# A change to a kernel

A Trainium2 kernel in raw Bass. Each change is traced through the code before it is run; then its result is given, and at the end why.

## The inputs

From the reference program:

~~~python
D_MODEL = 1024
BATCH = 1
SEQ = 256
DEPTH = 1
ATT_HEADS = 16
ATT_KV_HEADS = 2
ATT_HEAD_DIM = 64
WINDOW = 128
ROPE_DIM = ATT_HEAD_DIM // 4
ROPE_THETA = 500000.0
ML_HEADS = 8
ML_QK_DIM = 64
ML_V_DIM = 128
ML_CHUNK = 64
GATE_CAP = 15.0
PEER_HEADS = 8
PEER_KEY_DIM = 128
N_KEYS = 128
N_EXPERTS = N_KEYS * N_KEYS
PEER_TOPK = 16
PEER_TOKEN_BLOCK = 128
EPS = 1e-6
ATT_Q_W = ATT_HEADS * ATT_HEAD_DIM
ATT_KV_W = ATT_KV_HEADS * ATT_HEAD_DIM
ML_QK_W = ML_HEADS * ML_QK_DIM
ML_V_W = ML_HEADS * ML_V_DIM
IN_SPLITS = (ATT_Q_W, ATT_KV_W, ATT_KV_W, ML_QK_W, ML_QK_W, ML_V_W, ML_HEADS, ML_HEADS, ML_V_W, D_MODEL, D_MODEL)
IN_WIDTH = ATT_Q_W + 2 * ATT_KV_W + 2 * ML_QK_W + 2 * ML_V_W + 2 * ML_HEADS + 2 * D_MODEL
SB_HEADS = 8
SB_HEAD_DIM = 64
SB_WIDTH = SB_HEADS * SB_HEAD_DIM
Q_BLOCK = 128
HG_HEADS = 4
HG_KEY_DIM = 128
HG_VAL_DIM = 128
HG_KEY_WIDTH = HG_HEADS * HG_KEY_DIM
HG_WIDTH = HG_HEADS * HG_VAL_DIM
HG_CHUNK = 64
MIX_WIDTH = SB_WIDTH + HG_WIDTH
def setup_inputs(seed=0):
    out = dict(first_inputs(seed))
    for name, value in second_inputs(seed + 1).items():
        if name != "x":
            out[name + "_2"] = value
    return out
def setup_inputs(seed=0):
    import zlib
    import numpy as np
    out = dict(_drawn_inputs(seed))
    spreads = {}
    factors = {'ml_i_bias': 8.0,
     'q_norm_gain': 6.15,
     'k_norm_gain': 6.124,
     'attn_sinks': 28.399,
     'ml_out_norm_gain': 3.222,
     'norm1_g_2': 4.511,
     'q_norm_g_2': 25.824,
     'k_norm_g_2': 27.954,
     'lb_table_2': 3.214,
     'hg_norm_g_2': 8.0,
     'norm2_g_2': 13.508}
    for name, (base, spread) in spreads.items():
        noise = np.random.default_rng([zlib.crc32(name.encode()), seed]).standard_normal(out[name].shape)
        drawn = base * np.exp(spread * noise) if base else spread * noise
        out[name] = __import__('jax').numpy.asarray(drawn.astype(out[name].dtype))
    for name, factor in factors.items():
        out[name] = (out[name] * factor).astype(out[name].dtype)
    return out
~~~

## The kernel

This version passes the check below. Parts that the changes do not touch are left out, as marked.

~~~python
from contextlib import ExitStack
import numpy as np
import concourse.bass as bass
from concourse import mybir
F32 = mybir.dt.float32
R32 = mybir.dt.float32r
U32 = mybir.dt.uint32
I32 = mybir.dt.int32
ALU = mybir.AluOpType
ACT = mybir.ActivationFunctionType
AX = mybir.AxisListType.X
P = 128
S = 256
NB = S // P
# ... lines 15 to 18 left out
AH, AKV, AD = 16, 2, 64
ROPE = AD // 4
RH = ROPE // 2
ROPE_THETA = 500000.0
MH, MQ, MV = 8, 64, 128
# ... lines 24 to 28 left out
AK0 = AQ0 + AH * AD
AV0 = AK0 + AKV * AD
MQ0 = AV0 + AKV * AD
# ... lines 32 to 42 left out
ATT_GROUPS = ((0, 0, 8), (0, 8, 8), (1, 0, 4), (1, 4, 4), (1, 8, 4), (1, 12, 4))
NATT = len(ATT_GROUPS)
PROBS = 8 * (P + 1)
ABANK = (3, 0, 1, 2)
SCORES = (4, 6, 4, 4, 4, 4, 4, 4)
# ... lines 48 to 53 stand in the diff
SQUARE_BANK = (1, 6)
XBANK = (6, 7, 3, 2)
SBANK = (3, 1, 2, 0)
OUT2_BANK = ((3, 1), (2, 7))
SBW = SH * SD
# ... lines 59 to 61 left out
CW = 512
LB = 3
# ... lines 64 to 73 left out
KEPT_ORDER = (("hf", "hq", "hv"), ("hv", "hf", "hq"))
# ... lines 75 to 79 left out
HALF = CW // 2
# ... lines 81 to 89 left out
def inv_freq():
    return (np.float32(ROPE_THETA) ** (-np.arange(0, ROPE, 2, dtype=np.float32) / np.float32(ROPE))).astype(np.float32)
def build(nc, a, out):
    ctx = ExitStack()
    with ctx:
# ... lines 95 to 97 left out
        def sem(name):
            if name not in made:
                made[name] = ctx.enter_context(nc.semaphore(name))
            return made[name]
# ... lines 102 to 117 left out
        ps = ctx.enter_context(nc.psum_tensor("ps", [P, 8, 512], F32))
# ... lines 119 to 141 left out
        turn = kept_flat[:, 2944:3072].rearrange("p (w q b r) -> p w q b r", w=4, q=2, b=NB)
# ... lines 143 to 155 left out
        p1 = one.take(NB, AH * AD + 2 * AKV * AD + 2 * MH)
# ... lines 157 to 160 left out
        mo = one.take(NB, MH * MV)
# ... lines 162 to 183 left out
        sq = Area(at_gates).take(NB * HALF)
        rt = Area(at_gates + 512).take(4, NB, 4, RH)
# ... lines 186 to 281 left out
        ang = sb("ang", [P, 4, NB, RH])
        cs = sb("cs", [P, 2, NB, RH])
        posf = sb("posf", [P, NB])
        hst = sb("hst", [P, 3, 8])
# ... lines 286 to 310 left out
            return w.rearrange("(t p) n -> p t n", p=P)
        w1 = wview(a["w_in"])
        chunks = []
        halves = []
        def add_split(name, *views):
# ... lines 316 to 322 stand in the diff
                return
            add_split(name, *[w[:, :, c0 + g * HALF:c0 + (g + 1) * HALF] for g in range(2)])
        add_split("kv", w1[:, :, AK0:MQ0])
        for nm, c0, c1 in (("aq", AQ0, AK0), ("mq", MQ0, MK0), ("mk", MK0, MV0), ("mv", MV0, MI0), ("mo", MO0, GA0), ("gates", GA0, W1N)):
            for c in range(c0, c1, CW):
                add_columns(nm, w1, c)
        NW1 = len(chunks)
        WIDE1 = len([nm for nm, _ in chunks if nm in WIDE])
        for nm in ("w_branch_attn", "w_branch_mlstm", "w_out"):
            for c in range(2):
                add_columns(nm, wview(a[nm]), c * CW)
# ... lines 334 to 336 left out
        NQUERY = len(chunks)
        for c in range(2):
            add_columns("query", v, c * CW)
        NPEER = len(chunks)
        w2 = wview(a["w_in_2"])
        w2_order = (("qk", 0), ("qk", 1), ("v", 2), ("hg", 6), ("g2", 9), ("g2", 10), ("g2", 7), ("g2", 8))
        for nm, c in w2_order:
            add_columns(nm, w2, c * CW)
        N2 = len(chunks)
        WIDE2 = len([nm for nm, _ in chunks[NPEER:N2] if nm in WIDE])
        v = wview(a["w_branch_2"])
        for nm, t in (("branch_hg", KU), ("branch_sb", 0)):
            add_split(nm, *[v[:, t:t + KU, g * CW:(g + 1) * CW] for g in range(2)])
        NOUT = len(chunks)
        v = wview(a["w_out_2"])
        for c in range(2):
            add_columns("out_2", v, c * CW)
        NFFN = len(chunks)
# ... lines 355 to 365 left out
        ffn_chunk = [n for n in range(NFFN, len(chunks)) if chunks[n][0] == "gate_up"]
        unit = {half: 2 * u for u, half in enumerate(half for half in halves if chunks[half[0]][0] != "query")}
        ffn_halves = [half for half in halves if half[0] >= NFFN]
        down_half = [half for half in ffn_halves if chunks[half[0]][0] == "down"]
        ffn_unit = [unit[n, 0] for n in ffn_chunk]
        FLAT = ("down", "branch_sb", "branch_hg") + WIDE
        early = unit[NPEER, 0] // 2 % 2
# ... lines 373 to 375 left out
        kept_q = [rows_w[:, i, :].rearrange("p (t c) -> p t c", c=HALF) for i in (5 - early, 7 - early)]
        RAW_SLOTS = [q for q, (where, i) in enumerate(PLACES) if where == "ring" and i < 4]
        SPLIT_SLOTS = [q for q, (where, i) in enumerate(PLACES) if where == "ring" and i >= 4]
        assert len(PLACES) == NS
        XN_SLOT = PLACES.index(("xn", 0))
        loads = {}
        per_slot = {}
        for n, (nm, views) in enumerate(chunks):
# ... lines 384 to 389 stand in the diff
            half = ring[:, n % SLOTS, :, :].rearrange("p t c -> p (t c)")
            if n == 0:
                return half[:, 0:KT * (HALF + 2 * MH)].rearrange("p (t c) -> p t c", c=HALF + 2 * MH)
            half = half[:, g * KT * HALF:(g + 1) * KT * HALF]
            return half.rearrange("p (t c) -> p t c", c=HALF)
        def split_units(n, g):
            cols = HALF if chunks[n][0] in FLAT else chunks[n][1][g].shape[2] + (2 * MH if n == 0 else 0)
            return [(unit[n, g] + v, slice(v * KU, (v + 1) * KU), cols) for v in range(2)]
        THIRD, LAST = unit[NQUERY - 1, 0], unit[NQUERY - 1, 1]
# ... lines 399 to 406 left out
        def upper_parts(act, n, g, first=0, last=2):
            for u, t, cols in split_units(n, g)[first:last]:
                if n == 0 and t.start == 0:
                    act.wait_ge(sem("unit_loaded"), 16)
                else:
                    act.wait_ge(slot_sem(n, g), loads[n, g])
                if n == 0 and t.start == 0:
                    act.wait_ge(sem("gate_cols"), 16)
                if LAST <= u < LAST + 2:
                    act.wait_ge(sem("unit_used"), u - 5)
                elif u >= 4 and not THIRD <= u < LAST:
                    act.wait_ge(sem("unit_used"), u - 3)
                act.activation(hi_of(n, u)[:, t, 0:cols], raw_half(n, g)[:, t, 0:cols], ACT.Copy).then_inc(sem("hi_ready"), 1)
        def lower_parts(pool, n, g, first=0, last=2):
            for u, t, cols in split_units(n, g)[first:last]:
                pool.wait_ge(sem("hi_ready"), u + 1)
                pool.tensor_tensor(lo_of(n, u)[:, t, 0:cols], raw_half(n, g)[:, t, 0:cols], hi_of(n, u)[:, t, 0:cols].bitcast(F32),
                                   ALU.subtract).then_inc(sem("lo_ready"), 1)
        def halves_of(first, last):
            return [(n, g) for n in range(first, last) for g in range(len(chunks[n][1]))]
        halves1 = halves_of(0, NPEER)
        N1H = len(halves_of(0, NW1))
        NQK = len(halves_of(0, 3))
# ... lines 430 to 432 left out
        after1 = [[] for _ in halves1]
# ... lines 434 to 460 left out
        def _(sp):
            for b in range(NB):
                sp.dma_start(xres[:, b, :], a["x"][b * P:(b + 1) * P, :]).then_inc(sem(f"x_loaded{b}"), 16)
            for n, (nm, views) in enumerate(chunks):
# ... lines 465 to 469 left out
                if n == NO1:
                    sp.wait_ge(sem("in_turned"), TURNED_HM + 4)
                    sp.dma_start(n2row, a["n2row"]).then_inc(sem("sk_loaded"), 16)
                    sp.dma_start(kept_w[1], w2[:, :, 3 * CW:4 * CW]).then_inc(sem("kept_loaded"), 16)
# ... lines 474 to 477 left out
                for g, v in enumerate(views):
                    m = n - SLOTS
                    if m >= 0 and chunks[m][0] != "query":
                        for half in ((g,) if len(chunks[m][1]) == 2 else (0,)):
                            sp.wait_ge(sem("lo_ready"), unit[m, half] + 2)
                    if nm == "down":
                        to = raw_half(n, g).rearrange("p (r t) c -> p r (t c)", r=2)
                    elif nm in FLAT:
                        to = raw_half(n, g).rearrange("p t c -> p (t c)").rearrange("p (t c) -> p t c", c=CW)
                    else:
                        to = raw_half(n, g)[:, :, 0:v.shape[2]]
                    if n == 0:
                        m = v.shape[1] // 2
                        sp.dma_start(to[:, 0:m, :], v[:, 0:m, :]).then_inc(sem("unit_loaded"), 16)
                        to, v = to[:, m:, :], v[:, m:, :]
                    if (n, g) == (NPEER + 1, 1):
                        sp.wait_ge(sem("x3_ready"), 2)
                    if (n, g) == (NQUERY + 1, 1):
                        sp.wait_ge(sem("unit_used"), unit[NO1, 1] + 2)
                        for e in range(2):
                            sp.dma_start(kept_q[e], w2[:, :, 5 * CW + e * HALF:5 * CW + (e + 1) * HALF]).then_inc(sem("kept_loaded"), 16)
                    sp.dma_start(to, v).then_inc(slot_sem(n, g), 16)
                    if (n, g) == (NQUERY, 0):
                        sp.wait_ge(sem("unit_used"), unit[NO1 - 1, 1] + 2)
                        sp.dma_start(kept_w[2], w2[:, :, 4 * CW:5 * CW]).then_inc(sem("kept_loaded"), 16)
# ... lines 503 to 515 left out
            def link(ins):
                step[0] += 1
                ins.then_inc(sem("pool_step"), 1)
                pool.wait_ge(sem("pool_step"), step[0])
# ... lines 520 to 584 left out
                        pool.wait_ge(sem("unit_used"), LAST)
                    elif p == 1:
                        pool.wait_ge(sem("unit_used"), LAST + 2)
# ... lines 588 to 601 left out
        def _(pe):
            n_half = [0]
            def begin_half(evac, first, apart=0):
                h = n_half[0]
                if h - first >= LB + apart:
                    pe.wait_ge(sem(evac), h - first - LB + 1 - apart)
                elif h - first >= LB:
                    pe.wait_ge(sem("qk_left"), h - first - LB + 1)
                n_half[0] += 1
                return ps[:, (h - first + (2 if apart else 0)) % LB, :]
            def split_half(n, g, tok, bank, x_hi=hT_hi, x_lo=hT_lo, mixed=None, fresh=None):
                for u, ts, cols in split_units(n, g):
                    pe.wait_ge(sem("lo_ready"), u + 1)
                    hi, lo = hi_of(n, u), lo_of(n, u)
                    for t in range(ts.start, ts.stop):
                        if mixed is not None and t % 2 == 0:
                            pe.wait_ge(sem("mixed"), mixed + t // 2 + 1)
                        if fresh is not None:
                            pe.wait_ge(sem("in_low"), fresh + max(t + 1, 2))
                        for j in range(2):
                            js = slice(j * P, (j + 1) * P)
                            if tok:
                                to = bank[:, j * cols:(j + 1) * cols] if n else ps[:, 2 + j, 0:cols]
                                x_h, x_l = x_hi[:, t, js], x_lo[:, t, js]
                                parts = ((x_h, hi[:, t, 0:cols]), (x_h, lo[:, t, 0:cols]), (x_l, hi[:, t, 0:cols]))
                            else:
                                to = bank[:, j * S:(j + 1) * S]
                                parts = ((hi[:, t, js], x_hi[:, t, :]), (hi[:, t, js], x_lo[:, t, :]), (lo[:, t, js], x_hi[:, t, :]))
                            for e, (still, moving) in enumerate(parts):
                                ins = pe.matmul(to, still, moving, start=(t == 0 and (j == 0 or n == 0) and e == 0), stop=(t == KT - 1 and e == 2),
# ... lines 632 to 638 stand in the diff
                        pe.wait_ge(sem("in_low"), fresh)
                    hi, lo = [w[:, u // 2 % 2].rearrange("p a c -> p (a c)").rearrange("p (t c) -> p t c", c=CW) for w in (w_hi, w_lo)]
# ... lines 641 to 647 stand in the diff
                                pe.wait_ge(sem("in_low"), fresh + t + 1)
                            x_h, x_l = hT_hi[:, t, js], hT_lo[:, t, js]
                            for e, (still, moving) in enumerate(((x_h, hi[:, i, :]), (x_h, lo[:, i, :]), (x_l, hi[:, i, :]))):
                                ins = pe.matmul(banks[j], still, moving, start=(t == 0 and e == 0), stop=(t == KT - 1 and e == 2), skip_group_check=True)
                        if j == 0 and t == KT - 1:
                            ins.then_inc(sem("block_done"), 1)
                    ins.then_inc(sem("unit_used"), 1)
# ... lines 655 to 666 left out
            def turn_qk(b):
                pe.wait_ge(sem("qk_left"), NQK)
# ... lines 669 to 672 left out
                for j in range(10):
                    src = p1[:, b, j * P:(j + 1) * P] if j < 8 else kd[:, b, (j - 8) * P:(j - 7) * P]
                    ins = pe.transpose(ps[:, 4 + j // 4, (j % 4) * P:(j % 4 + 1) * P], src, ident[:])
                ins.then_inc(sem("qk_turned"), 1)
            def attend(k):
                if k >= 3:
# ... lines 679 to 682 left out
                    for i in range(2):
                        for kb in range(b + 1):
                            v = p1[:, kb, AV0 + h0 // 8 * AD:AV0 + (h0 // 8 + 1) * AD]
                            moving = pt[:, 4 * kb + i:4 * kb + 4:2, :] if b else pt[:, i::2, :]
                            ins = pe.matmul(ps[i * AD:(i + 1) * AD, 3, 0:n * AD], v, moving, start=(kb == 0), stop=(kb == b))
# ... lines 688 to 699 left out
                if k < NATT:
# ... lines 701 to 707 left out
                    for i in range(n):
                        h = h0 + i
                        r = slice((h % 2) * AD, (h % 2 + 1) * AD)
                        ins = pe.matmul(ps[:, 4 + i % 2, (i // 2) * nk:(i // 2 + 1) * nk], qT[r, h // 2, b * P:(b + 1) * P],
                                        kT[r, h // (AH // AKV), 0:nk], start=True, stop=True)
                    ins.then_inc(sem("scores"), 1)
            def gate_rows(_):
                pe.wait_ge(sem("gates_tok"), 1)
                pe.wait_ge(sem("qk_left"), 1)
# ... lines 717 to 721 left out
            def spread(part):
                if part == 0:
                    pe.wait_ge(sem("sel_ready"), 1)
                    pe.wait_ge(sem("rows_gates"), 1)
                else:
                    pe.wait_ge(sem("rows_ready"), 1)
                    for b in range(NB):
                        for k, r in enumerate((3, 5)):
# ... lines 730 to 735 stand in the diff
                    ins.then_inc(sem("m_spread"), 1)
            def memory(j):
                if j >= 1:
                    w = MV + 1
                    for g in (2 * j - 2, 2 * j - 1):
# ... lines 741 to 749 left out
                if j < MH // 2:
# ... lines 751 to 755 left out
                    for i in range(2):
                        r = slice(i * MQ, (i + 1) * MQ)
# ... lines 758 to 770 left out
                for t in (2 * i, 2 * i + 1):
                    for b in range(NB):
                        ins = pe.transpose(ps[:, 4 + i, (t % 2) * S + b * P:(t % 2) * S + (b + 1) * P], xres[:, b, t * P:(t + 1) * P], ident[:])
                ins.then_inc(sem("in_turned"), 1)
            idle_products(4)
# ... lines 776 to 787 stand in the diff
                        pe.wait_ge(sem("p1_evac"), N1H + k - 3 - NQK)
                    else:
                        pe.wait_ge(sem("att_split"), NATT)
                    split_half(n, g, False, ps[:, ABANK[k], :], attT_hi, attT_lo)
                for what, k in after1[i]:
                    do[what](k)
            for k, (n, g) in enumerate(halves_of(NML, NO1)):
                split_half(n, g, False, ps[:, 4 + k, :], hmT_hi, hmT_lo, fresh=None if k else LOW_HM)
            def out_block(g, b, first, last):
                n = NQUERY - 1
                hi, lo = hi_of(n, unit[n, g]), lo_of(n, unit[n, g])
                to = ps[:, OUT_BANK[b][g], 0:HALF]
                bs = slice(b * P, (b + 1) * P)
                for t in range(first, last):
                    if b == 0 and t % KU == 0:
                        pe.wait_ge(sem("lo_ready"), unit[n, g] + t // KU + 1)
                    x_h, x_l = mixT_hi[:, t, bs], mixT_lo[:, t, bs]
                    for e, (still, moving) in enumerate(((x_h, hi[:, t, :]), (x_h, lo[:, t, :]), (x_l, hi[:, t, :]))):
                        ins = pe.matmul(to, still, moving, start=(t == 0 and e == 0), stop=(t == KT - 1 and e == 2), skip_group_check=True)
                    if b and t % KU == KU - 1:
                        ins.then_inc(sem("unit_used"), 1)
# ... lines 809 to 815 left out
            def key_scores(r):
# ... lines 817 to 820 left out
                for h in range(0 if r else 1, PR):
                    for p in range(2):
                        half = slice(p * (P // 2), (p + 1) * (P // 2))
# ... lines 824 to 826 left out
            def first_scores(_):
                pe.wait_ge(sem("sk_loaded"), 32)
                pe.wait_ge(sem("q_evac"), 1)
                for p in range(2):
                    half = slice(p * (P // 2), (p + 1) * (P // 2))
# ... lines 832 to 909 left out
            def kept_step(b, i):
                nm, t = KEPT_ORDER[b][i // KT], i % KT
# ... lines 912 to 1044 left out
            for v, (x_hi, x_lo) in enumerate(((ohgT_hi, ohgT_lo), (osbT_hi, osbT_lo))):
# ... lines 1046 to 1048 left out
                for g in range(2):
                    for u, _, _ in split_units(N2 + v, g):
                        pe.wait_ge(sem("lo_ready"), u + 1)
                        hi, lo = [w[:, u // 2 % 2].rearrange("p a c -> p (a c)").rearrange("p (t c) -> p t c", c=CW) for w in (w_hi, w_lo)]
                        for j in range(4):
                            to = ps[:, SBANK[2 * g + j // 2] if v else 4 + 2 * g + j // 2, (j % 2) * S:(j % 2 + 1) * S]
# ... lines 1055 to 1059 left out
                        ins.then_inc(sem("unit_used"), 1)
# ... lines 1061 to 1081 left out
                    ins.then_inc(sem("unit_used"), 1)
# ... lines 1083 to 1102 left out
                        ins.then_inc(sem("unit_used"), done)
# ... lines 1104 to 1135 left out
                    ins.then_inc(sem("unit_used"), 1)
# ... lines 1137 to 1150 left out
        def _(act):
            step = [0]
            def link(ins):
                step[0] += 1
                ins.then_inc(sem("act_step"), 1)
                act.wait_ge(sem("act_step"), step[0])
            act.dma_start(raw_half(0, 0)[:, :, HALF:HALF + 2 * MH], w1[:, :, MI0:MO0]).then_inc(sem("gate_cols"), 16)
# ... lines 1158 to 1162 left out
            for b in range(NB):
                act.wait_ge(sem(f"x_loaded{b}"), 16)
                link(act.activation(xn1[:, b, :], xres[:, b, :], ACT.Square, accum_out=ss[:, b:b + 1]))
# ... lines 1166 to 1171 left out
            upper_parts(act, 0, 0, 0, 1)
            act.wait_ge(sem("gain_loaded"), 16)
            upper_x1(0)
            upper_parts(act, 0, 0, 1)
            upper_x1(KU)
            upper_parts(act, *halves1[1])
# ... lines 1178 to 1182 left out
            seen = [chunks[n][0] for n in range(N2)]
            blocks = [0]
            OUT_BLOCKS = 2
            def wide_bank(n, b, apart):
                if b == 0:
                    blocks[0] += 1
# ... lines 1189 to 1199 stand in the diff
                        if nm == "mv":
                            ins = act.activation(mva[:, b, 4 * c:4 * c + 4, 0:MV], bank.rearrange("p (h v) -> p h v", v=MV), ACT.Copy)
                        else:
                            ins = act.activation(mo[:, b, c * CW:(c + 1) * CW], bank, ACT.Copy)
                        ins.then_inc(sem("p1_evac"), 1)
                    return
                act.wait_ge(sem("unit_used"), unit[n, g] + 2)
                bank = ps[:, (h + 2) % LB, :]
                col = c * CW + g * HALF
                by_block = bank.rearrange("p (b c) -> p b c", b=NB)
                if nm == "kv":
                    act.activation(p1[:, :, AV0:MQ0], ps[:, 2:4, AKV * AD:HALF], ACT.Copy)
# ... lines 1212 to 1220 stand in the diff
                    ins = act.activation(dst[:, 2 * g:2 * g + 2, :], bank.rearrange("p (a b) -> p a b", a=2), ACT.Copy)
                else:
                    dst = sga if c < 2 else sgm
                    t = 4 * (c % 2) + 2 * g
                    ins = act.activation(dst[:, t:t + 2, :], bank.rearrange("p (a b) -> p a b", a=2), ACT.Sigmoid)
                ins.then_inc(sem("p1_evac"), 1)
# ... lines 1227 to 1230 left out
            def qk_root(i):
                act.wait_ge(sem("qk_ms"), i + 1)
                n = NB * (4 if i else AKV)
                link(act.activation(hst[:, 1, 0:n], hst[:, 0, 0:n], ACT.Ln, scale=1.0 / AD, bias=eps_col[:, 0:1]))
                act.activation(hst[:, 2, 0:n], hst[:, 1, 0:n], ACT.Exp, scale=-0.5).then_inc(sem("qk_root"), 1)
# ... lines 1236 to 1242 left out
            def sink_in(k):
                b, h0, n = ATT_GROUPS[k]
                act.activation(probs_of(k)[:, :, P * (b + 1):P * (b + 1) + 1], sinks[:, h0:h0 + n].unsqueeze(2), ACT.Copy).then_inc(sem("sink_in"), 1)
# ... lines 1246 to 1248 left out
            def attend(k):
# ... lines 1250 to 1258 left out
                if k >= 3:
                    b, h0, n = ATT_GROUPS[k - 3]
                    act.activation(attT_hi[:, h0 // 2:(h0 + n) // 2, b * P:(b + 1) * P],
                                   ps[:, 3, 0:n * AD].rearrange("p (a b) -> p a b", b=P), ACT.Copy).then_inc(sem("att_hi"), 1)
# ... lines 1263 to 1290 left out
            def memory(j):
                for h in (2 * j - 2, 2 * j - 1):
# ... lines 1293 to 1295 left out
                    for b in range(NB):
                        ins = act.activation(hjunk, bank[:, b, 0:MV], ACT.Square, accum_out=ssn[:, b, h:h + 1])
# ... lines 1298 to 1303 left out
                act.activation(den[:, 2, :, :], den[:, 2, :, :], ACT.Exp, scale=-0.5).then_inc(sem("hm_root"), 1)
            def mo_gate(_):
                act.wait_ge(sem("p1_evac"), N1H - 8 - NQK)
                act.activation(mo, mo, ACT.Sigmoid).then_inc(sem("mo_ready"), 1)
            act1 = [[] for _ in halves1]
# ... lines 1309 to 1315 stand in the diff
            for part in range(3):
                act1[6 + part].append((spread, part))
            act1[TURN].append((turn_qk, 0))
            act1[TURN + 1].append((turn_qk, 1))
            act1[TURN + 1].append((sinks_in, 0))
            for k in range(NATT + 3):
                act1[ATT0 + k].append((attend, k))
            act1[MEM0 - 1].append((mo_gate, 0))
            for j in range(1, MH // 2 + 1):
                act1[MEM0 + j].append((memory, j))
# ... lines 1326 to 1332 stand in the diff
            upper_parts(act, *halves1[N1H + 2])
            for t in range(KT):
                act.wait_ge(sem("in_turned"), TURNED_HM + t // 2 + 1)
                act.activation(hmT_hi[:, t, :], ps[:, 4 + t // 2, (t % 2) * S:(t % 2 + 1) * S], ACT.Copy,
                               scale=mlgain[:, t:t + 1]).then_inc(sem("in_hi"), 1)
            upper_parts(act, *halves1[N1H + 3])
# ... lines 1339 to 1350 left out
            def squares_x2(i, b0=0, b1=NB):
                act.wait_ge(sem("x2_ready"), i + 1 if i < 2 else 2 * b0 + i + 1)
                for b in range(b0, b1):
                    act.activation(sqx[:, b, i, :], xres[:, b, i * HALF:(i + 1) * HALF], ACT.Square, accum_out=ssq[:, b, i:i + 1]).then_inc(sem("x_sq"), 1)
# ... lines 1355 to 1358 left out
            upper_parts(act, NML, 0)
            upper_parts(act, NML, 1)
            upper_parts(act, NML + 1, 0)
            upper_mix1(0)
            upper_parts(act, NML + 1, 1)
            upper_mix1(1)
            upper_parts(act, NO1, 0)
            upper_mix1(2)
            upper_parts(act, NO1, 1)
            upper_mix1(3)
            upper_parts(act, NO1 + 1, 0)
            upper_parts(act, NO1 + 1, 1)
# ... lines 1371 to 1437 left out
            def leave_first(_):
# ... lines 1439 to 1441 left out
                act.activation(h2[:, 0, :], xres[:, 0, :], ACT.Square, accum_out=ssq[:, 0, 0:1]).then_inc(sem("x3_sq"), 1)
# ... lines 1443 to 1457 left out
            def leave_kept(b, c):
                act.wait_ge(sem("qk2_done"), KEPT * b + c + 1)
                nm = KEPT_ORDER[b][c]
# ... lines 1461 to 1463 left out
                else:
                    to, f = (hf[b], ACT.Sigmoid) if nm == "hf" else (hq[b], ACT.Silu)
# ... lines 1466 to 1485 left out
            def squares(b):
                act.wait_ge(sem("o_done"), b + 1)
                act.activation(osq[b], ps[:, READ_BANK[b], :].rearrange("p (a b) -> p a b", a=HH), ACT.Square).then_inc(sem("osq_ready"), 1)
# ... lines 1489 to 1559 left out
            def leave2(n, g):
                nm = chunks[n][0]
# ... lines 1562 to 1568 left out
                act.wait_ge(sem("unit_used"), unit[n, g] + 2)
# ... lines 1570 to 1585 left out
            def head_squares(c):
                act.wait_ge(sem("p2_evac"), 2 * c + 2)
                act.activation(sqs[c], qk2[:, :, c * SBW:(c + 1) * SBW], ACT.Square).then_inc(sem("head_sq"), 1)
# ... lines 1589 to 1675 left out
            def hidden_hi(c):
                act.wait_ge(sem("hid_sum"), c + 1)
                if c >= 4:
                    act.wait_ge(sem("unit_used"), unit[down_half[c - 4]] + 2)
# ... lines 1680 to 1696 left out
        def _(dve):
            step = [0]
            def link(ins):
                step[0] += 1
                ins.then_inc(sem("dve_step"), 1)
                dve.wait_ge(sem("dve_step"), step[0])
            def scaled_x1(b):
                dve.wait_ge(sem("r_ready"), b + 1)
                for c in range(2):
                    dve.tensor_scalar(xn1[:, b, c * CW:(c + 1) * CW], xres[:, b, c * CW:(c + 1) * CW], rr[:, b:b + 1], None,
# ... lines 1707 to 1710 left out
            turn0, turns = [ps[:, 1, k * NB * RH:(k + 1) * NB * RH] for k in range(2)]
            whole, wrap = [ang[:, k, :, :].rearrange("p a b -> p (a b)") for k in range(2)]
            for b in range(NB):
                ins = dve.tensor_scalar(turn0[:, b * RH:(b + 1) * RH], freq[:], posf[:, b:b + 1], None, ALU.mult)
            link(ins)
            scaled_x1(1)
            link(dve.tensor_scalar(turns, turn0, 1.0 / (2 * np.pi), MAGIC, ALU.mult, ALU.add))
            link(dve.tensor_scalar(whole, turns, MAGIC, None, ALU.subtract))
            for part in TWO_PI_PARTS:
                link(dve.scalar_tensor_tensor(out=turn0, in0=whole, scalar=-part, in1=turn0, op0=ALU.mult, op1=ALU.add))
            link(dve.tensor_scalar(turns, turn0, np.pi / 2, None, ALU.add))
            link(dve.tensor_scalar(wrap, turns, np.pi, -2 * np.pi, ALU.is_gt, ALU.mult))
            link(dve.tensor_tensor(turns, turns, wrap, ALU.add))
            dve.tensor_scalar(ang[:, 2, :, :].rearrange("p a b -> p (a b)"), turns, PI_IN, -PI_IN, ALU.min, ALU.max)
            dve.tensor_scalar(ang[:, 3, :, :].rearrange("p a b -> p (a b)"), turn0, PI_IN, -PI_IN, ALU.min, ALU.max).then_inc(sem("angles"), 1)
            for t in range(KT):
                dve.wait_ge(sem("in_hi"), t // 2 * 2 + 2)
                dve.scalar_tensor_tensor(out=hT_lo[:, t, :], in0=ps[:, 4 + t // 2, (t % 2) * S:(t % 2 + 1) * S], scalar=gcol[:, 0, t:t + 1],
                                         in1=hT_hi[:, t, :].bitcast(F32), op0=ALU.mult, op1=ALU.subtract).then_inc(sem("in_low"), 1)
            dve.wait_ge(sem("small_loaded"), NSMALL * 16)
            for first in (0, AD):
                dve.memset(qkcol[first:first + ROPE, :], 1.0)
            dve.wait_ge(sem("sines"), 1)
            for k, (wave, side) in enumerate(((0, 0), (1, 1), (0, 1), (1, 0))):
                ins = dve.tensor_tensor(turn[:, k, :, :, :], cs[:, wave, :, :].unsqueeze(1).broadcast_to([P, 2, NB, RH]),
                                        qkgain[:, :, side * RH:(side + 1) * RH].unsqueeze(2).broadcast_to([P, 2, NB, RH]), ALU.mult)
            link(ins)
            dve.wait_ge(sem("gates_left"), 1)
            mif = p1[:, :, MQ0:MQ0 + 2 * MH]
            for k in range(2):
                ins = dve.tensor_tensor(gt[:, k, :, :], mif[:, :, k * MH:(k + 1) * MH], ifbias[:, k:k + 1, :].broadcast_to([P, NB, MH]), ALU.add)
            ins.then_inc(sem("gates_raw"), 1)
            def qk_squares(i):
                n = NB * (4 if i else AKV)
# ... lines 1745 to 1770 stand in the diff
                    for two in range(2):
                        ins = dve.tensor_copy(kdv[:, :, :, two, :], raw)
                ins.then_inc(sem("qk_left"), 1)
            qk_squares(0)
# ... lines 1775 to 1784 left out
            one_row = ones[0:MH, 0:1].broadcast_to([MH, S])
            link(dve.tensor_tensor_scan(b_row, one_row, raw_f, 0.0, ALU.mult, ALU.add))
            link(dve.tensor_tensor(d_row, raw_i, b_row, ALU.subtract))
            link(dve.tensor_tensor_scan(m_row, d_row, one_row, 0.0, ALU.max, ALU.mult))
            dve.tensor_tensor(rows[:, 5, :], b_row, m_row, ALU.add)
            link(dve.tensor_scalar(rows_r[:, 0, :], m_row, -1.0, None, ALU.mult))
            dve.scalar_tensor_tensor(out=rows_r[:, 1, :], in0=m_row, scalar=-1.0, in1=rows_r[:, 0, :].bitcast(F32), op0=ALU.mult,
                                     op1=ALU.subtract).then_inc(sem("m_rows"), 1)
# ... lines 1793 to 1797 left out
            mi3 = mask_inc[:].unsqueeze(1)
            for j in range(4):
                bank = ps[:, 4 + j, :].rearrange("p (h b c) -> p h b c", h=2, b=2)
                dve.tensor_copy(wl[:, 2 * j:2 * j + 2, 1, :], bank[:, :, 1, :])
                dve.tensor_tensor(wl[:, 2 * j:2 * j + 2, 0, :], bank[:, :, 0, :], mi3.broadcast_to([P, 2, P]), ALU.add)
                ins = dve.tensor_tensor(wl[:, 2 * j:2 * j + 2, 2, :], bank[:, :, 1, :], mi3.broadcast_to([P, 2, P]), ALU.add)
            ins.then_inc(sem("wl_masked"), 1)
            def scores_in(k):
                b, h0, n = ATT_GROUPS[k]
                nk = P * (b + 1)
                m3 = mask_band[:, 1 - b:2, :].rearrange("p a b -> p (a b)").unsqueeze(1)
# ... lines 1809 to 1819 left out
            def normalize(k):
# ... lines 1821 to 1826 left out
                dve.tensor_tensor(x, x, a_[:, 2, 0:n].unsqueeze(2).broadcast_to([P, n, nk]), ALU.mult).then_inc(sem("probs"), 1)
            def att_low(k):
# ... lines 1829 to 1831 left out
                dve.tensor_tensor(attT_lo[:, t, b * P:(b + 1) * P], ps[:, 3, 0:n * AD].rearrange("p (a b) -> p a b", b=P),
                                  attT_hi[:, t, b * P:(b + 1) * P].bitcast(F32), ALU.subtract).then_inc(sem("att_split"), 1)
# ... lines 1834 to 1863 left out
            def gate_att(k):
                bank = ps[:, ABANK[k], :].rearrange("p (a b) -> p a b", a=2)
                n, g = halves1[N1H + k]
                dve.wait_ge(sem("p1_evac"), N1H - NQK)
                dve.wait_ge(sem("unit_used"), unit[n, g] + 2)
                link(dve.tensor_tensor(bank, bank, sga[:, 2 * k:2 * k + 2, :], ALU.mult))
            for t in range(KT):
                dve.wait_ge(sem("in_hi"), HI_HM + t // 2 * 2 + 2)
                dve.scalar_tensor_tensor(out=hmT_lo[:, t, :], in0=ps[:, 4 + t // 2, (t % 2) * S:(t % 2 + 1) * S], scalar=mlgain[:, t:t + 1],
                                         in1=hmT_hi[:, t, :].bitcast(F32), op0=ALU.mult, op1=ALU.subtract).then_inc(sem("in_low"), 1)
            for k in range(4):
                gate_att(k)
            def mix_low(k):
                dve.wait_ge(sem("mixed_hi"), k + 1)
                t = slice(2 * k, 2 * k + 2)
                dve.tensor_tensor(mixT_lo[:, t, :], ps[:, 4 + k, :].rearrange("p (a b) -> p a b", a=2),
                                  mixT_hi[:, t, :].bitcast(F32), ALU.subtract).then_inc(sem("mixed"), 1)
            for k, (n, g) in enumerate(halves_of(NML, NO1)):
                t = slice(2 * k, 2 * k + 2)
                bank = ps[:, 4 + k, :].rearrange("p (a b) -> p a b", a=2)
                dve.wait_ge(sem("unit_used"), unit[n, g] + 2)
                link(dve.tensor_tensor(sgm[:, t, :], bank, sgm[:, t, :], ALU.mult))
                dve.tensor_tensor(bank, ps[:, ABANK[k], :].rearrange("p (a b) -> p a b", a=2), sgm[:, t, :], ALU.add).then_inc(sem("mixed_sum"), 1)
# ... lines 1887 to 1889 left out
            def add_half(i, n, g, ready, bank):
                dve.wait_ge(sem("unit_used"), unit[n, g] + 2)
                x = xres[:, :, i * HALF:(i + 1) * HALF]
                dve.tensor_tensor(x, x, ps[:, bank, :].rearrange("p (b c) -> p b c", b=NB), ALU.add).then_inc(sem(ready), 1)
            def add_block(g, b):
                if b:
                    dve.wait_ge(sem("unit_used"), unit[NQUERY - 1, g] + 2)
# ... lines 1897 to 1899 left out
                dve.tensor_tensor(x, x, ps[:, OUT_BANK[b][g], 0:HALF], ALU.add).then_inc(sem("x2_ready"), 1)
# ... lines 1901 to 2008 left out
            def shifted_best(h):
                dve.tensor_tensor(gate4[:, 0, h, :], bv[:, h, :], bv[:, h, 0:1].broadcast_to([P, TOPK]),
                                  ALU.subtract).then_inc(sem("best_shifted"), 1)
# ... lines 2012 to 2061 left out
            def lower_bounds(part):
                if part == 0:
                    link(dve.tensor_tensor(lbs[:, 0, :], lbt[:, 0, :], lbt[:, 1, :], ALU.max))
                    dve.tensor_tensor(lbs[:, 1:3, :], lbt[:], lbs[:, 0:1, :].broadcast_to([P, 2, HH]), ALU.subtract).then_inc(sem("lb_shifted"), 1)
# ... lines 2066 to 2086 left out
            def diff(b, k):
# ... lines 2088 to 2092 left out
                if L <= 32:
                    dve.tensor_tensor(x, s, last[:, :, L - 1:L].broadcast_to([P, HH * P // (2 * L), 2 * L]), ALU.subtract).then_inc(done, 1)
                    return
                first, second = slice(0, 64), slice(64, P)
                if L == 64:
                    dve.tensor_copy(x[:, :, second], s[:, :, second])
                    dve.tensor_tensor(x[:, :, first], s[:, :, first], last[:, :, 63:64].broadcast_to([P, HH, 64]), ALU.subtract).then_inc(done, 1)
                elif b:
                    dve.tensor_copy(x[:, :, first], s[:, :, first])
                    dve.tensor_tensor(x[:, :, second], s[:, :, second], last[:, :, 63:64].broadcast_to([P, HH, 64]), ALU.add).then_inc(done, 1)
                else:
                    link(dve.tensor_tensor(ctot, s[:, :, 63], s[:, :, P - 1], ALU.add))
                    dve.tensor_tensor(x[:, :, second], s[:, :, second], s[:, :, P - 1:P].broadcast_to([P, HH, 64]), ALU.subtract)
                    dve.tensor_tensor(x[:, :, first], s[:, :, first], ctot.unsqueeze(2).broadcast_to([P, HH, 64]), ALU.subtract).then_inc(done, 1)
# ... lines 2107 to 2137 left out
            def head_sums(c):
                dve.wait_ge(sem("head_sq"), c + 1)
                dve.tensor_reduce(hst2[:, 0, :, c * SH:(c + 1) * SH], sqs[c].rearrange("p b (h d) -> p b h d", d=SD), AX, ALU.add).then_inc(sem("sb_ms"), 1)
# ... lines 2141 to 2190 left out
            for c in range(2):
                cs_ = slice(c * CW, (c + 1) * CW)
                dve.scalar_tensor_tensor(out=xres[:, 1, cs_], in0=pick_row(PICKS - 1, D + c * CW, CW), scalar=wgt[:, 1, TOPK - 1:TOPK],
                                         in1=ps[:, 4 + c, :], op0=ALU.mult, op1=ALU.add).then_inc(sem("x3_ready"), 1)
# ... lines 2195 to 2220 left out
            def soft_max(j):
                dve.wait_ge(sem("sp_ln"), j + 1)
                z, e = [v[:, 2 * j:2 * j + 2, :, :].rearrange("p k a b -> p (k a b)") for v in (zm, sp_)]
                dve.scalar_tensor_tensor(out=e, in0=z, scalar=0.0, in1=e, op0=ALU.max, op1=ALU.add).then_inc(sem("sp_ready"), 1)
            def log_w(k):
                dve.wait_ge(sem("rest_done"), k + 1)
                dve.tensor_tensor(zm[:, k, :, :], zm[:, k, :, :], ps[:, 4:6, 0:3 * P], ALU.subtract).then_inc(sem("logw_ready"), 1)
            def osb_low(k):
                dve.wait_ge(sem("osb_hi"), k + 1)
                dve.tensor_tensor(osbT_lo[:, k, :], ps[:, 3, 0:S], osbT_hi[:, k, :].bitcast(F32), ALU.subtract).then_inc(sem("osb_split"), 1)
# ... lines 2231 to 2264 left out
            for v in range(2):
                dve.wait_ge(sem("g2_ready"), v + 1)
                for k in range(4):
                    if k % 2 == 0:
                        dve.wait_ge(sem("unit_used"), unit[N2 + v, k // 2] + 2)
# ... lines 2270 to 2273 left out
                    else:
                        link(dve.tensor_tensor(sg2[1][:, t, :], bank, sg2[1][:, t, :], ALU.mult))
                        gated = ps[:, 4 + k, :].rearrange("p (a b) -> p a b", a=2)
                        dve.tensor_tensor(gated, gated, sg2[1][:, t, :], ALU.add).then_inc(sem("mixed_sum"), 1)
                        if k % 2:
                            for i in (k - 1, k):
                                dve.wait_ge(sem("mixed_hi"), 4 + i + 1)
                                ti_ = slice(2 * i, 2 * i + 2)
                                dve.tensor_tensor(mixT2_lo[:, ti_, :], ps[:, 4 + i, :].rearrange("p (a b) -> p a b", a=2),
                                                  mixT2_hi[:, ti_, :].bitcast(F32), ALU.subtract).then_inc(sem("mixed"), 1)
            def lower_x4(i):
                for t in (2 * i, 2 * i + 1):
                    dve.wait_ge(sem("in_hi"), HI_X4 + 2 * i + 2)
                    dve.scalar_tensor_tensor(out=hT_lo[:, t, :], in0=ps[:, 4 + i, (t % 2) * S:(t % 2 + 1) * S], scalar=gcol[:, 3, t:t + 1],
                                             in1=hT_hi[:, t, :].bitcast(F32), op0=ALU.mult, op1=ALU.subtract).then_inc(sem("in_low"), 1)
            def add_wide(c, b):
                if b:
                    dve.wait_ge(sem("unit_used"), unit[NOUT + c, 1] + 2)
# ... lines 2292 to 2294 left out
                dve.tensor_tensor(x, x, ps[:, OUT2_BANK[c][b], :], ALU.add).then_inc(sem("x4_ready"), 1)
# ... lines 2296 to 2301 left out
            dve.tensor_reduce(ms[:], ssq[:, :, 0:2], AX, ALU.add).then_inc(sem("x4_sum"), 1)
# ... lines 2303 to 2307 left out
            for c in range(NFF):
                dve.wait_ge(sem("unit_used"), ffn_unit[c] + 2)
# ... lines 2310 to 2313 left out
                dve.wait_ge(sem("unit_used"), ffn_unit[c] + 4)
# ... lines 2315 to 2317 left out
                dve.tensor_tensor(hid_lo[:, c % 4, :, :], up, hid_hi[:, c % 4, :, :].bitcast(F32), ALU.subtract).then_inc(sem("hid_ready"), 1)
            for b in range(NB):
                for e in range(2):
                    es = slice(e * CW, (e + 1) * CW)
                    dve.wait_ge(sem("down_done"), 2 * b + e + 1)
                    dve.scalar_tensor_tensor(out=xres[:, b, es], in0=ps[:, 4 + 2 * b + e, :], scalar=rr[:, b:b + 1], in1=xres[:, b, es],
                                             op0=ALU.mult, op1=ALU.add).then_inc(sem("x5_ready"), 1)
# ... lines 2325 to 2367 left out
~~~

## The check

Each version is built for the chip and then run in the instruction-level simulator with its race detector on. The run must end, and the outputs must be finite and agree with the reference within bounds. A version can fail by a data race, a semaphore race, a deadlock, NaN or inf, wrong values, a read of memory that it has not written, or a refusal by the build. The simulator fills memory that was never written with NaN and refuses most reads of bytes that still belong to an earlier tile.

## Change 1, to the kernel above

~~~diff
--- before.py
+++ after.py
@@ -48,6 +48,7 @@
 OUT_BANK = ((1, 2), (3, 0))
 TURN_BANK = ((6, 7), (4, 5))
 HEAD_BANK = (1, 2)
+HEADS_BANK = 7
 KEPT_BANK = ({"hf": 0, "hq": 1, "hv": 1}, {"hv": 1, "hf": 0, "hq": 3})
 LEVEL_BANK = (0, 3)
 READ_BANK = (0, 7)
@@ -316,7 +317,7 @@
             for g in range(len(views)):
                 halves.append((len(chunks), g))
             chunks.append((name, views))
-        WIDE = ('mv', 'mo', 'v', 'qk', 'out_2')
+        WIDE = ('aq', 'mv', 'mo', 'v', 'qk', 'out_2')
         def add_columns(name, w, c0):
             if name in WIDE:
                 add_split(name, *[w[:, g * KU:(g + 1) * KU, c0:c0 + CW] for g in range(2)])
@@ -384,6 +385,8 @@
             for g in range(len(views)):
                 per_slot[n % SLOTS, g] = per_slot.get((n % SLOTS, g), 0) + 16
                 loads[n, g] = per_slot[n % SLOTS, g]
+        def heads_bank(c, b):
+            return ps[:, HEADS_BANK if c and b else (2 * c + b) % LB, :]
         def slot_sem(n, g):
             return sem(f"w_loaded{n % SLOTS}{'ab'[g]}")
         def raw_half(n, g):
@@ -632,7 +635,7 @@
                                                 skip_group_check=True)
                     ins.then_inc(sem("unit_used"), 1)
             banks = [None, None]
-            def split_wide(n, g, evac, first, apart=0, fresh=None):
+            def split_wide(n, g, evac, first, apart=0, fresh=None, second=None):
                 for u, ts, _ in split_units(n, g):
                     pe.wait_ge(sem("lo_ready"), u + 1)
                     if fresh is not None:
@@ -641,7 +644,11 @@
                     for j in range(2):
                         js = slice(j * P, (j + 1) * P)
                         if g == 0 and u % 2 == 0:
-                            banks[j] = begin_half(evac, first, apart)
+                            if j and second is not None:
+                                n_half[0] += 1
+                                banks[j] = second
+                            else:
+                                banks[j] = begin_half(evac, first, apart)
                         for i in (2 * (u % 2), 2 * (u % 2) + 1):
                             t = g * KU + i
                             if fresh is not None and j:
@@ -730,6 +737,8 @@
                             pe.matmul(ps[:, 3, (2 * k + b) * MH:(2 * k + b + 1) * MH], rows[:, r, b * P:(b + 1) * P],
                                       ident[0:MH, 0:MH], start=True, stop=True)
                 for h in range(part * 5, 5 + part * 3):
+                    if h == 6:
+                        pe.wait_ge(sem("qk_left"), NQK)
                     for e in range(2):
                         ins = pe.matmul(ps[:, 4 + h // 2, (h % 2) * S:(h % 2 + 1) * S], sel_r[:, h, :], rows_r[:, e, :], start=(e == 0), stop=(e == 1))
                 if part:
@@ -776,12 +785,12 @@
             do = {"turn_qk": turn_qk, "attend": attend, "gate_rows": gate_rows, "spread": spread, "memory": memory, "turn_hm": turn_hm}
             for i, (n, g) in enumerate(halves1[0:N1H + 4]):
                 if i < N1H:
-                    if i == 2:
+                    if i == 1:
                         pe.wait_ge(sem("angles"), 1)
                     if chunks[n][0] in WIDE:
-                        split_wide(n, g, "p1_evac", 0, NQK)
+                        split_wide(n, g, "p1_evac", 0, NQK, second=ps[:, HEADS_BANK, :] if n == 2 else None)
                     else:
-                        split_half(n, g, chunks[n][0] in ("aq", "kv"), begin_half("p1_evac", 0, NQK), fresh=None if i else 0)
+                        split_half(n, g, n == 0, begin_half("p1_evac", 0, NQK), fresh=None if i else 0)
                 else:
                     k = i - N1H
                     if k:
@@ -1189,11 +1198,19 @@
                     act.wait_ge(sem("block_done"), blocks[0] + (OUT_BLOCKS if n >= NPEER else 0))
                 else:
                     act.wait_ge(sem("unit_used"), unit[n, 1] + 2)
-                return ps[:, (unit[n, 0] // 2 + b + apart) % LB, :]
+                return heads_bank(n - 1, b) if n in (1, 2) else ps[:, (unit[n, 0] // 2 + b + apart) % LB, :]
             def leave1(n, g):
                 h = unit[n, g] // 2
                 nm = chunks[n][0]
                 c = seen[:n].count(nm)
+                if nm == "aq":
+                    for b in range(NB if g else 0):
+                        bank = wide_bank(n, b, 2)
+                        act.activation(sq, bank, ACT.Square).then_inc(sem("qk_squared"), 1)
+                        if b == 0:
+                            upper_parts(act, n + 1, 1, 0, 1)
+                            qk_root(2 * c + 1)
+                    return
                 if nm in WIDE:
                     for b in range(NB if g else 0):
                         bank = wide_bank(n, b, 2)
@@ -1212,9 +1229,6 @@
                     act.activation(p1[:, :, MQ0:MQ0 + 2 * MH], ps[:, 2:4, HALF:HALF + 2 * MH], ACT.Copy).then_inc(sem("gates_left"), 1)
                     act.activation(sq[:, 0:NB * AKV * AD].rearrange("p (b c) -> p b c", b=NB), ps[:, 2:4, 0:AKV * AD],
                                    ACT.Square).then_inc(sem("qk_squared"), 1)
-                    return
-                if nm == "aq":
-                    act.activation(sq, bank, ACT.Square).then_inc(sem("qk_squared"), 1)
                     return
                 if nm in ("mq", "mk"):
                     dst = mqT if nm == "mq" else mkT
@@ -1309,7 +1323,7 @@
             act1[0].append((gates_tanh, 0))
             act1[1].append((gates_soft, 0))
             act1[1].append((sel_in, 0))
-            for i in range(NQK):
+            for i in (0, 2, 4):
                 act1[i].append((qk_root, i))
             act1[3].append((gate_rows, 0))
             act1[3].append((row_exp, 0))
@@ -1326,7 +1340,7 @@
             act1[MEM0 + MH // 2 + 1].append((hm_root, 0))
             for i, (n, g) in enumerate(halves1[0:N1H]):
                 leave1(n, g)
-                upper_parts(act, *halves1[i + 2])
+                upper_parts(act, *halves1[i + 2], 1 if i in (2, 4) else 0)
                 for part, k in act1[i]:
                     part(k)
             act.preload_act_table_set(LOG_EXP)
@@ -1745,26 +1759,30 @@
                 dve.wait_ge(sem("qk_squared"), i + 1)
                 dve.tensor_reduce(hst[:, 0, 0:n], sq[:, 0:n * AD].rearrange("p (h d) -> p h d", d=AD), AX, ALU.add).then_inc(sem("qk_ms"), 1)
             def qk_rotate(i):
-                n = 4 if i else AKV
-                bank = ps[:, (i + 2) % LB, :].rearrange("p (b c) -> p b c", b=NB) if i else ps[:, 2:4, 0:AKV * AD]
-                first = (i - 1) * HALF if i else AK0
-                to = p1[:, :, first:first + n * AD].rearrange("p b (h d) -> p b h d", d=AD)
+                n = 8 if i else AKV
+                c, blocks = (i - 1) // 2, slice((i - 1) % 2, (i - 1) % 2 + 1) if i else slice(0, NB)
+                nb = blocks.stop - blocks.start
+                bank = heads_bank(c, blocks.start).unsqueeze(1) if i else ps[:, 2:4, 0:AKV * AD]
+                first = c * CW if i else AK0
+                to = p1[:, blocks, first:first + n * AD].rearrange("p b (h d) -> p b h d", d=AD)
                 dve.wait_ge(sem("qk_root"), i + 1)
-                root = hst[:, 2, 0:NB * n].rearrange("p (b h) -> p b h", b=NB)
+                root = hst[:, 2, 0:nb * n].rearrange("p (b h) -> p b h", b=nb)
                 raw = bank.rearrange("p b (h d) -> p b h d", d=AD)
                 root4 = root.unsqueeze(3)
                 r1, r2 = raw[:, :, :, 0:RH], raw[:, :, :, RH:ROPE]
-                rope = turn[:, :, 0 if i else 1, :, :]
-                waves = [rope[:, k, :, :].unsqueeze(2).broadcast_to([P, NB, n, RH]) for k in range(4)]
-                dve.tensor_tensor((to if i else raw)[:, :, :, ROPE:AD], raw[:, :, :, ROPE:AD], root4.broadcast_to([P, NB, n, AD - ROPE]), ALU.mult)
-                link(dve.tensor_tensor(raw[:, :, :, 0:ROPE], raw[:, :, :, 0:ROPE], root4.broadcast_to([P, NB, n, ROPE]), ALU.mult))
-                dve.tensor_tensor(rt[:, 1, :, 0:n, :], r2, waves[1], ALU.mult)
-                link(dve.tensor_tensor(rt[:, 3, :, 0:n, :], r1, waves[3], ALU.mult))
+                rope = turn[:, :, 0 if i else 1, blocks, :]
+                low_turn, high_turn = [rt[:, k, :, :, :].rearrange("p b h r -> p (b h) r")[:, 0:nb * n, :].rearrange("p (b h) r -> p b h r", b=nb)
+                                       for k in (1, 3)]
+                waves = [rope[:, k, :, :].unsqueeze(2).broadcast_to([P, nb, n, RH]) for k in range(4)]
+                dve.tensor_tensor((to if i else raw)[:, :, :, ROPE:AD], raw[:, :, :, ROPE:AD], root4.broadcast_to([P, nb, n, AD - ROPE]), ALU.mult)
+                link(dve.tensor_tensor(raw[:, :, :, 0:ROPE], raw[:, :, :, 0:ROPE], root4.broadcast_to([P, nb, n, ROPE]), ALU.mult))
+                dve.tensor_tensor(low_turn, r2, waves[1], ALU.mult)
+                link(dve.tensor_tensor(high_turn, r1, waves[3], ALU.mult))
                 dve.tensor_tensor(r1, r1, waves[0], ALU.mult)
                 link(dve.tensor_tensor(r2, r2, waves[2], ALU.mult))
                 out_ = to if i else raw
-                dve.tensor_tensor(out_[:, :, :, 0:RH], r1, rt[:, 1, :, 0:n, :], ALU.subtract)
-                ins = dve.tensor_tensor(out_[:, :, :, RH:ROPE], r2, rt[:, 3, :, 0:n, :], ALU.add)
+                dve.tensor_tensor(out_[:, :, :, 0:RH], r1, low_turn, ALU.subtract)
+                ins = dve.tensor_tensor(out_[:, :, :, RH:ROPE], r2, high_turn, ALU.add)
                 if i == 0:
                     link(ins)
                     kdv = kd.rearrange("p b (h two d) -> p b h two d", two=2, d=AD)
~~~

### Trace

1. The hunks in order.
 - `HEADS_BANK = 7`: a new PSUM bank name.
 - `WIDE` gains `'aq'`: chunks 1 and 2 become row halves of 512 columns; `FLAT`, `WIDE1`, ring layout and `split_units` follow.
 - `heads_bank(c, b)`: bank of query chunk c, token block b.
 - `split_wide(..., second=None)`: block 1 may take a given bank.
 - `spread`: a wait on `qk_left` before h == 6.
 - PE main loop: `angles` wait at i == 1, `second` for n == 2, `split_half` token mode only for n == 0.
 - `wide_bank`, `leave1`: banks and Square for aq, an early `upper_parts` and `qk_root`.
 - `act1`: `qk_root` only for 0, 2, 4; the main loop skips one part for i in (2, 4).
 - `qk_rotate`: per chunk and block instead of per half.

2. Indices. Chunk 0 is kv, with one half; aq gives n = 1, 2 with two halves each. So halves1 is (0,0), (1,0), (1,1), (2,0), (2,1), (3,0)...; units 0, 2, 4, 6, 8, 10. NQK = len(halves_of(0,3)) = 5, as before. `add_split` gives two views either way, so `unit`, `loads` and slot counts keep their values. `early` depends on unit[NPEER,0] and is unchanged. WIDE1 rises by 2; its uses are in omitted lines, if any.

3. Banks in PE order. `begin_half` takes h = n_half. i = 0: h = 0, bank (0-0+2)%3 = 2, unused for n = 0, which writes `ps[:, 2 + j, ...]`, banks 2 and 3. n = 1: the two calls happen when `g == 0 and u % 2 == 0`; u = 2, j = 0 gives h = 1, bank 0; j = 1 gives h = 2, bank 1. n = 2: u = 6, j = 0 gives h = 3, bank 2; j = 1 counts h = 4 and takes bank 7. n = 3 begins at h = 5, bank 1. `heads_bank`: (0,0) is 0, (0,1) is 1, (1,0) is 2, (1,1) is 7. Both sides agree.

4. Waits of those calls. h = 3: h >= LB + 5 = 8 is false, h >= 3 is true: wait qk_left >= 3-0-3+1 = 1. This frees bank 2 from kv, whose qk_rotate(0) increments after reading `ps[:, 2:4]`. Does ACT also read bank 2 for kv? The V, gates and Square copies precede `qk_squared`, on which qk_left 1 rests through qk_ms and qk_root. h = 5: bank 1, wait qk_left >= 3. qk_rotate(2) is chunk 0, block 1, bank 1: good. h = 6 wants bank 2: qk_left >= 4, rotate(3) is chunk 1 block 0, bank 2. h = 7 wants bank 0: qk_left >= 5, more than enough. h = 8: p1_evac >= 8-3+1-5 = 1, which frees bank 1 from the h = 5 half. All hold.

5. Bank 7 before chunk 2. Who used it earlier? The x1 transposes fill `ps[:, 4 + t // 2, ...]`, banks 4 to 7, and DVE's hT_lo reads them. Unit 0's `fresh` waits on in_low up to max(t+1,2); by the end of kv in_low is 8, so bank 7 was read by DVE, and by ACT before it through in_hi. Closed. `turns`, `turn0` sit in bank 1, written by DVE before `angles`; formerly bank 1 was first written at i == 2 and now at i == 1, and the wait moved with it. ACT reads ang from SBUF, so bank 1 is free at `angles`.

6. Bank 7 afterwards. `spread(0)` runs h = 0 to 4: banks 4, 5, 6. `spread(1)` runs range(5, 8): h = 5 bank 6, h = 6, 7 bank 7; the new wait qk_left >= 5 covers rotate(4). `turn_qk` writes banks 4 to 6 and waits NQK as well. `gate_rows` follows `act1[3]` on the ACT side; its PSUM target is left out in part. Does the wait at h = 6 deadlock? qk_left 5 needs qk_root(4), which follows leave1 of (2,1), i = 4, and PE has issued units 8 and 9 by the time spread(1) runs if its slot is at or past i = 4. ACT has spread parts at 6 to 8; PE's placement is omitted, but rows_ready needs m_rows work after it.

7. Rows of PE's block completion. `split_wide` increments `block_done` when j == 0 and t == KT-1, so 1 per wide chunk. ACT counts `blocks[0] += 1` in `wide_bank` on b == 0. aq chunks count 1 and 2, mv 3: consistent, with both engines in chunk order. For b == 1 the wait is unit_used >= unit[n,1]+2 = 6 for n = 1, 10 for n = 2.

8. ACT at leave1(1,1), i = 2. `wide_bank(1,0)`: block_done >= 1, bank heads_bank(0,0) = 0. Square into `sq`, qk_squared 2. Then upper_parts(2,1,0,1): unit 8, wait unit_used >= 5. Then qk_root(1): qk_ms >= 2. Then b = 1: unit_used >= 6, Square into sq, qk_squared 3. After return upper_parts(*halves1[4], 1) does unit 9, then act1[2] qk_root(2). halves1[4] = (2,1): matches `n + 1, 1`. For i = 4: upper_parts(3,1,0,1), halves1[6] = (3,1), if mq gives two halves of each chunk: ML_QK_W is 512, one chunk, two halves. Order of hi_ready is kept.

9. Is there a deadlock there? block_done 1 needs unit 5's j = 0 products, lo_ready 6, ACT's upper of (1,1) at i = 0... issued before loop (halves1[1]) and at i = 0 (halves1[2]). Unit 8 waits unit_used >= 5: PE units 0 to 4 done; block_done fired within unit 5 proves that. Within unit 5, does j = 1 wait on anything? `banks` were taken at u = 4? Check: u % 2 == 0 and g == 0 with unit[1,0] = 2, so u = 2. No. For unit 9: unit_used >= 6, PE finishes unit 5 freely. Unit 6: bank wait qk_left >= 1; lo_ready 7 from upper (2,0) at i = 1. Good. At n = 3, u = 10, split_half waits qk_left >= 3, which needs qk_root(2), issued at i = 2. For (3,1), h = 6, qk_left >= 4 needs qk_root(3), inside leave1(2,1), which waits block_done 2: no reliance on (3,1). ACT's unit 12 wait there is unit_used >= 9; block_done 2 fires in unit 9, fine. Unit 13 at i = 4 waits unit_used >= 10, and unit 9 depends on nothing later.

10. `sq` hazards. ACT writes sq for b = 1 after qk_root(1) has waited qk_ms >= 2, DVE's reduction of the previous square done. Next chunk's first square follows qk_root(2). qk_squared(0) square of kv: qk_root(0) at act1[0] waits qk_ms 1. `sq` is NB*HALF = 512 columns; bank is 512. hst is written by DVE's reduce (i+1) while rotate reads hst[:,2]; ACT's qk_root writes hst[:,2] for i+1 after qk_ms i+2, whose reduction DVE issues after rotate(i) only if the loop runs squares after rotate. If squares(i+1) preceded rotate(i), old code had the same hazard; the order lines are after `qk_squares(0)` and omitted. qk_root(i) n = NB*4 = 8 for i > 0, equal to 8 heads of one block.

11. Does the earlier qk_root create a wait cycle? DVE must do squares(1) before ACT's qk_root(1) returns; squares(1) comes, at worst, after rotate(0), needing qk_root(0) from i = 0. Then squares(2) needs qk_squared 3, ACT after qk_root(1). rotate(1) needs qk_root(1). Either order works. But the place of DVE work between squares, such as the raw-row scan needing gate_rows, placed at PE i = ? and ACT act1[3], lies in omitted lines: rows rest on gates_soft at act1[1], before i = 2, and gate_rows' PE place is not visible.

12. Operands of qk_rotate. i = 1: c = 0, blocks slice(0,1); i = 2: c = 0, slice(1,2); 3: c = 1, 0; 4: c = 1, 1. i = 0: `(i-1)//2` = -1, unused because bank takes the other branch; the conditional binds to the second tuple element only, so blocks = slice(0, NB). first = 0 or 512. `root` = hst[:,2,0:8] as (1, 8): Square's layout [8 heads × 64] agrees. rt is [4, NB, 4, RH]; `p b h r -> p (b h) r` gives 8 rows, nb*n = 8 for i > 0 and 4 for i = 0; merging is contiguous. turn is p w q b r sliced by blocks. Two PSUM inputs? `raw` with SBUF `root4`; r1 with `waves` and rt in SBUF: one PSUM input each.

13. p1 writers and rows: bank of chunk 0 block 1 covers tokens 128 to 255, `p1[:, 1:2, ...]`, correct. Does ACT or PE touch bank 0 or 1 of the same quadrant while DVE rotates? ACT squares one bank while DVE rotates another; DVE's rotate waits qk_root, after the Square of that bank. PE: unit 5 finishes j = 1 in bank 1 while bank 0 is read; block_done is on the last j = 0 matmul. But for t order: loop is j outer, i inner, so j = 0 ends before j = 1 and no later write touches bank 0.

14. `gate_rows` waits qk_left >= 1 and its bank is in omitted lines; formerly qk_left 1 freed kv's banks 2 and 3, so bank 3 is the natural target, unused by aq now; spread part 1 also uses bank 3. `turn_qk` gate stands. Then mq at i = 5 uses `ps[:, (h + 2) % LB]`, h = unit/2 = 5, bank 1, as PE.

15. Weight layout. FLAT ring copy views `(t c)` with c = CW, 4 × 512 = 2048 per half; split_wide reads hi `p (t c)` with c = CW, i in 2*(u%2)..., t = g*4+i; cols HALF and t slice of 4 in upper_parts cover 1024 flat elements per unit, two 512-column rows: consistent. `u // 2 % 2` picks the hi buffer as mv does; an omitted hi_of may differ by n, but mv's units already alternate so.

16. Weighing. The riskiest new access is chunk 2's block 1 in bank 7, closed by in_low on entry and by `if h == 6: pe.wait_ge(sem("qk_left"), NQK)` on exit. The residue is placement in omitted lines, chiefly where PE runs `gate_rows` and `spread`, and DVE's order of squares and rotations. No fault follows from the printed lines; the forecast is a pass.

Verdict before the run: it passes the check (chance of passing: 77 in 100).

### Result

The version passed the check. It also gave the right result on a Trainium2 chip.

## Why change 1 passed

A near version failed with a data race:

~~~text
PsumBankConflict: PSUM bank conflict (core 0): PE WRITE(ps) and the earlier Activation READ(ps) both use PSUM bank 7, partitions 0-31, and nothing orders them: the earlier instruction is Activation instruction #54 and engine PE is only synchronized with Activation instructions through #49.
Prior Instruction I-7578 : ACT Activation wait:S[unit_used]>=10 out=[dt.float32@arena_set+2592:[[23808, 128], [1, 512]]] in=[dt.float32@ps_set+3584:[[4096, 128], [1, 512]], 0, 1, 0] func=ActivationFunctionType.Square  update:S[qk_squared]++1
[cut]
~~~

From that version to this one:

~~~diff
--- before.py
+++ after.py
@@ -738,4 +738,6 @@
                                       ident[0:MH, 0:MH], start=True, stop=True)
                 for h in range(part * 5, 5 + part * 3):
+                    if h == 6:
+                        pe.wait_ge(sem("qk_left"), NQK)
                     for e in range(2):
                         ins = pe.matmul(ps[:, 4 + h // 2, (h % 2) * S:(h % 2 + 1) * S], sel_r[:, h, :], rows_r[:, e, :], start=(e == 0), stop=(e == 1))
~~~

The riskiest place is PSUM bank 7. `heads_bank(1, 1)` now puts block 1 of the second query chunk there. ACT's Square and DVE's `qk_rotate(4)` read it, and then `spread(1)` has PE write h = 6 and 7 to `4 + h // 2` = 7.

The added `if h == 6: pe.wait_ge(sem("qk_left"), NQK)` keeps this right. With NQK = 5, the fifth `qk_left` comes from `qk_rotate(4)`. That waits for `qk_root` 5, behind `qk_ms` 5 and `qk_squared` 5, so both readers are done.

The near version lacked only these two lines. Its message names the ACT Square with `S[unit_used]>=10` and input `ps_set+3584`, which is 7 × 512: bank 7. PE was ordered with ACT only through #49, and the Square is #54. The message as printed, which is cut, does not name the PE instruction; it is likely the h = 6 product of `spread`. DVE's access was likely open too, but no message shows it. In the kernel before the change, the printed query lines used only banks 0 to 2.

The rule is in the message and the Trainium skill's page on PSUM: two engines on one bank and quadrant must be ordered. On entry, `in_low` reaching 8 in the kv chunk orders the x1 readers of bank 7.

The trace in hindsight. Step 6 decided it, with the chain back to ACT's Square supplied by steps 10 and 13; step 16 names the same bank and line. Step 13 is false where it says "no later write touches bank 0": h = 7 gives (7 + 2) % 3 = 0, and step 4 has the wait that covers it, `qk_left` >= 5. Steps 6, 11 and 14 rested on left-out lines: where PE runs `gate_rows` and `spread`, the bank of `gate_rows` (a guess at bank 3), and DVE's order. Step 10 left the order of squares and rotations to the old code, and step 15 left `hi_of` open. The pass settles these doubts for the checked run: no deadlock and no race was reported.

To carry over. When a change moves a result into a PSUM bank that another product writes later, list every reader of the new bank and find the wait before that next write that follows the last of them.
